# A change to a kernel

A Trainium2 kernel in raw Bass. Each change is traced through the code before it is run; then its result is given, and at the end why.

## The inputs

From the reference program:

~~~python
D_MODEL = 2048
BATCH = 1
SEQ = 512
DEPTH = 1
D_M = D_MODEL
N_M_HEADS = 8
M_V_DIM = D_M // N_M_HEADS
M_QK_DIM = M_V_DIM // 2
D_QK = N_M_HEADS * M_QK_DIM
D_G = D_MODEL
N_G_HEADS = 8
G_DIM = D_G // N_G_HEADS
D_MIX = D_M + D_G
CHUNK = 128
CONV_W = 4
EPS = 1e-6
COL_SIZES = (D_QK, D_QK, D_M, D_M, D_M, N_M_HEADS, N_M_HEADS, D_G, D_G, D_G)
D_IN = sum(COL_SIZES)
_first_inputs = first_inputs
_narrow_inputs = first_inputs
DEPTH_2 = 2
N_META = 16
D_MIX_2 = D_MODEL
CONV_W_2 = D_MIX_2 // 4
CONV_K = 31
HEAD_DIM = 64
N_HEADS = (D_MIX_2 // 2) // HEAD_DIM
N_KV = 4
GROUP = N_HEADS // N_KV
ATT_W = N_HEADS * HEAD_DIM
KV_W = N_KV * HEAD_DIM
WINDOW = 128
BLOCK = 128
ROT_DIM = HEAD_DIM // 4
ROPE_THETA = 500000.0
LRU_W = D_MIX_2 // 4
LRU_HEADS = 8
LRU_HEAD_DIM = LRU_W // LRU_HEADS
LRU_CONV_K = 4
LRU_C = 8.0
IN_WIDTHS = (CONV_W_2, CONV_W_2, CONV_W_2,
             ATT_W, KV_W, KV_W, ATT_W,
             LRU_W, LRU_W)
IN_TOTAL = sum(IN_WIDTHS)
LN_EPS = 1e-5
def setup_inputs(seed=0):
    out = dict(first_inputs(seed))
    for name, value in second_inputs(seed + 1).items():
        if name != "x":
            out[name + "_2"] = value
    return out
def setup_inputs(seed=0):
    import zlib
    import numpy as np
    out = dict(_drawn_inputs(seed))
    spreads = {}
    factors = {'ln_in_g_2': 2.855,
     'conv_dw_b_2': 8.0,
     'conv_ln_g_2': 52.567,
     'conv_ln_b_2': 53.044,
     'conv_pw_b_2': 38.531,
     'attn_sinks_2': 47.819,
     'lru_conv_b_2': 7.919,
     'lru_ba_2': 196.26,
     'lru_bx_2': 64.0,
     'ln_in_b_2': 3.76}
    for name, (base, spread) in spreads.items():
        noise = np.random.default_rng([zlib.crc32(name.encode()), seed]).standard_normal(out[name].shape)
        drawn = base * np.exp(spread * noise) if base else spread * noise
        out[name] = __import__('jax').numpy.asarray(drawn.astype(out[name].dtype))
    for name, factor in factors.items():
        out[name] = (out[name] * factor).astype(out[name].dtype)
    return out
~~~

## The kernel

This version passes the check below. Parts that the changes do not touch are left out, as marked.

~~~python
from contextlib import ExitStack
import numpy as np
import concourse.bass as bass
from concourse import mybir
F32 = mybir.dt.float32
F32R = mybir.dt.float32r
ACT = mybir.ActivationFunctionType
ALU = mybir.AluOpType
AX = mybir.AxisListType
ds = bass.ds
P = 128
D = 2048
# ... lines 13 to 15 left out
H = 8
# ... lines 17 to 25 left out
NM = 16
L = NM + S
# ... lines 28 to 32 left out
HD = 64
PAIR = HD // 4 // 2
NKV = 4
GROUP = 4
NH = NKV * GROUP
BLK = 128
# ... lines 39 to 81 left out
REAL = slice(NM, L)
# ... lines 83 to 88 left out
K_MASK = K_MASK0 + NM + BLK
K_CAUS = K_MASK + NM + 2 * BLK
K_COS = K_CAUS + NM
K_SIN = K_COS + L
K_ALL = K_SIN + L
# ... lines 94 to 113 left out
def program(nc, a, out):
# ... lines 115 to 127 left out
    with ExitStack() as ctx:
# ... lines 129 to 133 left out
            def take(self, name, shape, dt=F32):
                size = 4
                for n in shape[1:]:
                    size *= n
                t = nc.alloc_sbuf_tensor_at(name, shape, dt, offset=self.at)
                self.at += (size + 31) // 32 * 32
                assert self.at <= limit, (name, self.at - limit)
                return t
        r0 = Region(base)
        ps = Banks(ctx.enter_context(nc.psum_tensor("ps", [P, 8, 512], F32)))
# ... lines 144 to 147 left out
        ROWS_AT, SLOTS_AT = 64, 128
# ... lines 149 to 154 left out
        r0.at = wl_at + 64 + 4 * 4 * 256 * 4
        raw_at = r0.at
        raw = r0.take("w_raw", [P, 4, 4, 256])
        whb = nc.alloc_sbuf_tensor_at("w_high_blocks", [P, 4, KH, P], F32R, offset=placed(wh_at, SLOTS_AT))
        wlb = nc.alloc_sbuf_tensor_at("w_low_blocks", [P, 4, KH, P], F32R, offset=placed(wl_at, SLOTS_AT))
        wr = nc.alloc_sbuf_tensor_at("w_raw_blocks", [P, 4, KH, P], F32, offset=raw_at)
        ident = r0.take("ident", [P, P])
        ones = r0.take("ones", [P, P])
        tri_at = r0.at
# ... lines 164 to 167 left out
        at = r0.take("a_t", [P, ST, H])
        big = placed(r0.at, ROWS_AT)
        x1_at = [placed(at_, ROWS_AT) for at_ in (xh_at, xl_at)]
        assert all(v + KT * S * 4 <= at_ + KT * L * 4 for v, at_ in zip(x1_at, (xh_at, xl_at)))
        xh1 = nc.alloc_sbuf_tensor_at("x_high_rows", [P, KT, S], F32R, offset=x1_at[0])
        xl1 = nc.alloc_sbuf_tensor_at("x_low_rows", [P, KT, S], F32R, offset=x1_at[1])
        xs = nc.alloc_sbuf_tensor_at("x_scaled", [P, ST, D], F32, offset=big)
        ym_at = big + KT * S * 4
        xn = nc.alloc_sbuf_tensor_at("x_natural", [P, ST, D], F32, offset=ym_at)
# ... lines 177 to 180 left out
        yst = nc.alloc_sbuf_tensor_at("y_stage", [P, KT, S], F32, offset=big)
        acc = nc.alloc_sbuf_tensor_at("acc", [P, KT, S], F32, offset=ym_at)
        BLOCK = KH * SH * 4
        rx_ = Region(big)
        sblk, sf = {}, {}
        for n, name in ((B_S2, "s2"), (B_S1, "s1"), (B_S3, "s3")):
            hi_ = rx_.take(name + "_high", [P, KH, SH], F32R)
            sf[n] = nc.alloc_sbuf_tensor_at(name + "_sum", [P, KH, SH], F32, offset=rx_.at)
# ... lines 189 to 196 left out
        rg = Region(big + 2 * BLOCK)
# ... lines 198 to 204 left out
        assert rg.at <= big + 4 * BLOCK
        ws = nc.alloc_sbuf_tensor_at("w_spatial_natural", [P, H, P], F32, offset=big + 4 * BLOCK)
        rs = Region(big + 6 * BLOCK)
# ... lines 208 to 210 left out
        shared = rs.at
# ... lines 212 to 216 left out
        vf_at = rb.at
        vg = rb.take("v_gelu", [P, ST, DV])
        vgf = nc.alloc_sbuf_tensor_at("v_gelu_feature_major", [P, 2, S], F32, offset=vf_at)
        ug = rb.take("u_gelu", [P, 2, S])
        zg = rb.take("z_silu_g", [P, 2, S])
        s4_at = rb.at
        vn = rb.take("v_normed", [P, ST, DV])
        s4f = nc.alloc_sbuf_tensor_at("s4_sum", [P, KH, SH], F32, offset=s4_at)
# ... lines 225 to 230 left out
        assert rc.at <= work
# ... lines 232 to 235 left out
        zz_at = rc.at
        zz = rc.take("z_silu_m", [P, 2, S])
        vf = nc.alloc_sbuf_tensor_at("v_feature_major", [P, 2, S], F32, offset=zz_at)
        bc = rc.take("gate_bc", [P, 2, S])
        pj_at = rc.at
        pj = rc.take("p_tiles", [P, 5 * 256])
        sq = nc.alloc_sbuf_tensor_at("square", [P, 2, S], F32, offset=pj_at)
# ... lines 243 to 247 left out
        r2 = Region(big)
        res = r2.take("residual", [P, KT, L])
        y2_at = r2.at
        y2 = r2.take("y_layer", [P, KT, L])
        work2 = r2.at
        rr = Region(big)
        qrw = rr.take("q_roped", [P, 2, L])
        krw = rr.take("k_roped", [P, 2, L])
        v2_at = rr.at
        v2 = rr.take("v_tokens", [P, 3, L])
# ... lines 258 to 264 stand in the diff
        kshape = rr.take("shape_constants", [P, K_ALL - K_MASK])
        mas = kshape[:, 0:K_CAUS - K_MASK]
        mca = kshape[:, K_CAUS - K_MASK:K_COS - K_MASK]
        cos = kshape[:, K_COS - K_MASK:K_SIN - K_MASK]
        sin = kshape[:, K_SIN - K_MASK:K_ALL - K_MASK]
        assert rr.at <= y2_at, rr.at - y2_at
        chi = nc.alloc_sbuf_tensor_at("c_high", [P, CT, L], F32R, offset=big)
        clo = nc.alloc_sbuf_tensor_at("c_low", [P, CT, L], F32R, offset=big + CT * L * 4)
        cgt = nc.alloc_sbuf_tensor_at("c_gate_silu", [P, CT, L], F32, offset=big + 2 * CT * L * 4)
        rw = Region(work2)
        P1, PW = 2 * NM + BLK, 2 * NM + BLK + 3 * (NM + 2 * BLK)
        pb = rw.take("p_block", [P, 2, PW])
        pts = (pt0, rw.take("p_transposed_odd", [P, 7 * BLK]))
        agt = rw.take("a_gate_silu", [P, 2, L])
        cra = rw.take("c_raw", [P, TAPS - 1 + L])
        t1 = rw.take("tmp1", [P, L])
        rx = rw.take("rx_raw", [P, RTAPS + L])
        cacc = rw.take("c_partial", [P, L])
# ... lines 283 to 295 stand in the diff
        pq_g = nc.alloc_sbuf_tensor_at("product_copy_out", [P, SH], F32, offset=S3G + 2 * BLOCK + KH * P * 4)
        u2_g = nc.alloc_sbuf_tensor_at("partial_copy_out", [P, SH], F32, offset=S3G + 2 * BLOCK + KH * P * 4 + SH * 4)
        assert S3G + 2 * BLOCK + KH * P * 4 + 2 * SH * 4 <= limit
        sf_g = {n: nc.alloc_sbuf_tensor_at(f"out_sum{n}", [P, KH, SH], F32, offset=o)
                for n, o in ((B_S3, S3G + BLOCK), (B_S2, ym_at + 2 * BLOCK), (B_S1, ym_at + 3 * BLOCK), (B_S4, rn.at))}
        sblk_g = dict(sblk)
        sblk_g[B_S3] = (nc.alloc_sbuf_tensor_at("out_s3_high", [P, KH, SH], F32R, offset=S3G),
                        nc.alloc_sbuf_tensor_at("out_s3_low", [P, KH, SH], F32R, offset=S3G + BLOCK))
        mnat = nc.alloc_sbuf_tensor_at("meta_natural", [NM, D], F32, offset=rn.at)
# ... lines 305 to 313 left out
        csq = nc.alloc_sbuf_tensor_at("c_square", [P, CT, L], F32, offset=big + 3 * CT * L * 4)
        gbc = nc.alloc_sbuf_tensor_at("out_scale_bc", [P, D], F32, offset=ro.at + L * 4)
        bbc = nc.alloc_sbuf_tensor_at("out_bias_bc", [P, D], F32, offset=ro.at + L * 4 + D * 4)
        assert ro.at + L * 4 + 2 * D * 4 <= rn.at
        rn.at = (rn.at + 31) // 32 * 32
# ... lines 319 to 324 left out
        wh2 = nc.alloc_sbuf_tensor_at("w_high_last", [P, 4, 4, 256], F32R, offset=big)
        wl2 = nc.alloc_sbuf_tensor_at("w_low_last", [P, 4, 4, 256], F32R, offset=big + 4 * 4 * 256 * 4)
        assert 2 * 4 * 4 * 256 * 4 <= KT * L * 4
        htok = nc.alloc_sbuf_tensor_at("h_tokens", [P, ST, D], F32, offset=y2_at)
        def sem(name):
            return ctx.enter_context(nc.semaphore(name))
# ... lines 331 to 367 left out
        res_out = sem("res_out")
        c_last, sq_last = sem("c_last"), sem("sq_last")
        res_in = [sem(f"res_in{c}") for c in range(4)]
# ... lines 371 to 378 stand in the diff
        pt_done, pt_evac, pv_done, o_taken = sem("pt_done"), sem("pt_evac"), sem("pv_done"), sem("o_taken")
        c_taken, rw_in, r_conved, r_mm, r_act, r_act2, r_w, r_sqrt, lru_done, pads_ok = (
            sem("c_taken"), sem("rw_in"), sem("r_conved"), sem("r_mm"), sem("r_act"), sem("r_act2"), sem("r_w"), sem("r_sqrt"),
# ... lines 382 to 413 left out
        def _(sp):
# ... lines 415 to 444 left out
            with sp.Fori(PLAIN + 1, H) as h:
                for n, c in enumerate((C_VG, C_U, C_ZG)):
                    load_blocks(S_SGU + 3 * h - 3 * PLAIN + n, c + DV * h, c + DV * h + P)
            with sp.Fori(0, H) as h:
# ... lines 449 to 474 left out
            with sp.Fori(1, 8) as d:
# ... lines 476 to 505 left out
        def _(pool):
# ... lines 507 to 572 left out
            for l in range(LAYERS):
                real = l + 1 == LAYERS
                cc = REAL if real else slice(0, L)
# ... lines 576 to 580 left out
                with pool.Fori(0, NKV) as g:
                    pool.wait_ge(r_mm, 2 * NKV * l + 2 * g)
# ... lines 583 to 587 left out
                    G = NKV * l + g
# ... lines 589 to 591 left out
                    def normed(i):
# ... lines 593 to 598 left out
                        pool.tensor_tensor(p, p, small[:, 36:37].broadcast_to([P, NM + BLK]), ALU.mult).then_inc(p_first, 1)
# ... lines 600 to 626 left out
                if not real:
                    pool.wait_ge(r_conved, NKV * (l + 1))
                    parameters(l + 1)
            pool.wait_ge(lru_done, NKV * LAYERS)
# ... lines 631 to 633 left out
        def _(pe):
# ... lines 635 to 867 left out
            def norm_mean(n, q):
                c = span(n)[q]
                bank = ps[:, 4 + q, 0:c.stop - c.start]
                pe.wait_ge(ln_local, 2 * n + q + 1)
                pe.matmul(bank, early[:], dif[:, c], start=True, stop=False)
                for d in range(EARLY, KT):
                    last = pe.matmul(bank, ones[:], res[:, d, c], start=False, stop=(d == KT - 1))
                last.then_inc(ln_mean, 1)
            def norm_var(n, q):
                c = span(n)[q]
                w = c.stop - c.start
                bank = ps[:, 6 + q, 0:w]
                if n == 0:
                    pe.wait_ge(sq_last, last_squares(n, q) - LAST)
                    for d in range(LAST):
                        pe.matmul(bank, ones[:], fsq[:, d, H0 - w:H0], start=(d == 0), stop=False)
                pe.wait_ge(ln_m2, 2 * n + q + 1)
                pe.matmul(bank, ones[:], dsqs[:, c], start=(n > 0), stop=False)
                pe.wait_ge(sq_last, last_squares(n, q))
                for d in range(LAST):
                    last = pe.matmul(bank, ones[:], csl[:, d, 0:w], start=False, stop=(d == LAST - 1))
                last.then_inc(ln_mm, 1)
            def product(U, m, bank, tok, fill=None, end=None, hook=None):
                dst = ps[:, bank, 0:tok.stop - tok.start]
# ... lines 892 to 931 left out
            with pe.Fori(1, 6) as d:
                unit(U_OUT_M + d, 2 * KT, tok=slice(NM, L))
            finish(0, U_OUT_M + 6, 2 * KT, (slice(NM, H0), COLS[1]))
            def sum_features(src, n, bank, parts):
                for d in range(n):
                    for q, c in enumerate(parts):
                        last = pe.matmul(ps[:, bank + q, 0:c.stop - c.start], ones[:], src(d)[:, c],
                                         start=(d == 0), stop=(d == n - 1))
                return last
            for l in range(LAYERS):
# ... lines 942 to 961 left out
                unit(U + O_GRP, fill, wide=True, real=(real, real))
                def group(g, ending=None):
                    V = U + O_GRP + 4 * g
# ... lines 965 to 975 stand in the diff
                                pe.wait_ge(mo_ready, 2 * G)
# ... lines 977 to 987 stand in the diff
                            pe.wait_ge((p_first, p_ready)[n], A + i + 1)
                        pe.wait_ge(pt_evac, 4 * A + 4 * i + n)
                        if n == 1 and i == 2 and not real:
                            meta_queries(0)
                        c0 = NM if n == 0 else P1 + (n - 1) * (NM + 2 * BLK)
                        pe.transpose(ps[:, 6, 0:BLK], pb[:, i % 2, c0:c0 + BLK], ident[:])
                        if n > 0:
                            pe.transpose(ps[:, 6, BLK:2 * BLK], pb[:, i % 2, c0 + NM:c0 + NM + BLK], ident[:])
                            c0 += BLK
                        last = pe.transpose(ps[:, 6, 2 * BLK:3 * BLK], pb[:, i % 2, c0 + NM:c0 + NM + BLK], ident[:])
                        if n == 0 and not real:
                            last = pe.matmul(ps[:, 6, 3 * BLK:3 * BLK + NM], pb[:, i % 2, 0:BLK], ident[:, 0:NM],
                                             start=True, stop=True)
                        last.then_inc(pt_done, 1)
                    def meta_queries(c):
                        y = y2[:, ds(Y_ATT + 2 * g + c, 1), S:S + NM].squeeze(1)
                        return pe.matmul(ps[:, 6, 3 * BLK + 2 * NM:3 * BLK + 3 * NM], vm[:], y, start=True, stop=True)
                    def value_pair(c):
                        pe.wait_ge(o_taken, 2 * G + c)
                        if c == 0:
                            pe.wait_ge(vz_ready, G + 1)
                        pe.wait_ge(pt_evac, 4 * A + 8 * c + 8)
                        for b in range(ST):
                            e = min(b + 2, ST)
                            for h in range(2):
                                pe.matmul(ps[h * HD:(h + 1) * HD, 7, b * BLK:e * BLK], vz[:, b, :],
                                          pts[h][:, 2 * b * BLK:(b + e) * BLK], start=(b == 0),
# ... lines 1015 to 1026 left out
                    def recur(t):
                        if t == 0:
                            pe.wait_ge(r_conved, G + 1)
                            pe.wait_ge(rw_in, 64 * (G + 1))
                            pe.wait_ge(s_taken, 4 * A + 18)
                        else:
                            pe.wait_ge(r_act, 2 * G + 1)
# ... lines 1034 to 1054 left out
                def c_mean(n):
                    if n != 6:
                        return
                    pe.wait_ge(r_act, 2 * NKV * (l + 1))
                    pe.wait_ge(o_taken, 2 * NKV * (l + 1))
                    pe.wait_ge(c_taken, NKV * (l + 1))
                    if not real:
                        pe.wait_ge(mo_ready, 2 * NKV * (l + 1))
# ... lines 1063 to 1066 left out
                for g in range(NKV - 1):
                    group(g)
                group(NKV - 1, c_mean)
# ... lines 1070 to 1085 left out
                if not real:
                    with pe.Fori(0, 6) as d:
# ... lines 1088 to 1141 left out
        def _(act):
            passed_blocks = landed_blocks = 0
            def high(U, j):
# ... lines 1145 to 1147 left out
                act.activation(wh[:, j], raw[:, j], ACT.Copy).then_inc(hi_ready, 1)
# ... lines 1149 to 1153 left out
            def take(U, m, dst, src, fn=ACT.Copy, **kw):
                passed(U, m)
                act.activation(dst, src, fn, **kw).then_inc(evac, 1)
# ... lines 1157 to 1159 left out
            def gate_high(j):
                act.wait_ge(raw_full[j], 32)
                act.activation(wh[:, j, :, 0:2 * GW], raw[:, j, :, 0:2 * GW], ACT.Copy).then_inc(hi_ready, 1)
# ... lines 1163 to 1183 left out
            act.activation(par[:, 1, 0:ROWS1], ps[:, 1, 0:ROWS1], ACT.Copy).then_inc(par_ok, 1)
# ... lines 1185 to 1202 left out
            def high_block(s, i, slot, free):
# ... lines 1204 to 1212 left out
                act.activation(whb[:, slot], weight(s, i), ACT.Copy).then_inc(hi_ready, 1)
            def keep_p1(s, banks):
                act.wait_ge(piece_used, done(s, B_A11))
                act.wait_ge(c22, s + 1)
                act.activation(pq_at(s)[:], ps[:, banks[0], 0:SH], ACT.Copy).then_inc(pq_ok, 1)
            def keep_u2(s, banks):
                act.wait_ge(piece_used, done(s, B_S2))
                act.wait_ge(c12, s + 1)
                act.activation(u2_at(s)[:], ps[:, banks[0], 0:SH], ACT.Copy).then_inc(u2_ok, 1)
            def keep_q5(s, banks):
                act.wait_ge(piece_used, done(s, B_S1))
                act.wait_ge(c11, s + 2)
                act.activation(pq_at(s)[:], ps[:, banks[2], 0:SH], ACT.Copy).then_inc(pq_ok, 1)
# ... lines 1226 to 1234 left out
            def split_high(n, src, blocks=sblk):
                for q in range(2):
                    k = slice(4 * q, 4 * q + 4)
                    act.activation(blocks[n][0][:, k, :], src[:, k, :], ACT.Copy).then_inc(s_high, 1)
            act.sem_inc(c21, 1)
            for h in range(PLAIN):
# ... lines 1241 to 1276 left out
                if h == 0:
# ... lines 1278 to 1282 left out
                    act.activation(at[:].rearrange("p i h -> p (i h)"), ps[:, 7, 0:ST * H], ACT.Copy, scale=-1.0).then_inc(at_ok, 1)
# ... lines 1284 to 1310 left out
            def fill_piece(j, src, to, x=xh):
                for k in (4 * j, 4 * j + 2):
                    act.activation(x[:, k:k + 2, to], src[:, k:k + 2, :], ACT.Copy).then_inc(xh_done, 2)
# ... lines 1314 to 1465 left out
            def norm_mean(n, q):
                act.wait_ge(ln_mean, 2 * n + q + 1)
                c = span(n)[q]
                act.activation(mub[:, c], ps[:, 4 + q, 0:c.stop - c.start], ACT.Copy, scale=1.0 / D).then_inc(mu_ok, 1)
# ... lines 1470 to 1487 left out
            def finish(n, U, base, t, toks, K):
# ... lines 1489 to 1492 left out
                def part(s, V):
                    act.wait_ge(tmp_used, base + s + 1)
                    bank = (0, 2, 1, 3, 0, 2, 1, 3)[s]
                    take(V, s % 2, t[:, s % 2, 0:w[s // 4]], ps[:, bank, 0:w[s // 4]])
# ... lines 1497 to 1500 left out
                for m in range(2):
                    act.wait_ge(tmp_used, base + 2 + m + 1)
                    act.wait_ge(half_done, 2 * n + m + 1)
                    act.activation(t[:, m, 0:w[0]], ps[:, 1 + 2 * m, 0:w[0]], ACT.Copy).then_inc(half_evac, 1)
# ... lines 1505 to 1538 left out
            for l in range(LAYERS):
# ... lines 1540 to 1542 left out
                cc = REAL if real else slice(0, L)
                norm_mean(l, 1)
                square_last(l, 1)
                take(U + O_K, 0, krw[:, 0, COLS[0]], ps[:, 0, 0:H0])
# ... lines 1547 to 1551 left out
                take(U + O_K, 1, krw[:, 1, COLS[0]], ps[:, 2, 0:H0])
# ... lines 1553 to 1557 left out
                act.activation(v2[:, 0:2, 0:256], ps[:, 1, :].rearrange("p (b n) -> p b n", b=2), ACT.Copy)
# ... lines 1559 to 1564 left out
                take(U + O_K2, 0, krw[:, 0, COLS[1]], ps[:, 1, 0:L - H0])
                for j in range(4):
                    high(U + O_GRP, j)
                take(U + O_K2, 1, krw[:, 1, COLS[1]], ps[:, 2, 0:L - H0])
                act.wait_ge(zeros_ok, l + 1)
# ... lines 1570 to 1576 stand in the diff
                act.drain()
                act.activation(small[:, 41:45], plr(PL_LAM, CT), ACT.Abs)
                act.drain()
                act.activation(small[:, 41:45], small[:, 41:45], ACT.Exp, scale=-1.0).then_inc(lam_exp, 1)
# ... lines 1581 to 1585 left out
                def group(gp, s):
                    g = 2 * gp + s
                    V = U + O_GRP + 4 * g
                    G = NKV * l + g
# ... lines 1590 to 1596 stand in the diff
                            last = act.activation(z[:, e, 0:NM], k[:, 0:NM], ACT.Copy)
                        return last
                    def values():
                        act.wait_ge(pv_done, A)
                        for q in range(2):
                            act.activation(vz[:, 2 * q:2 * q + 2, :], v2[:, 1:3, ds(H0 * q + HD * g, HD)], ACT.Copy)
                        v = v2[0:NM, 0, ds(HD * g, HD)]
                        act.activation(vm[0:NM, 0:HD], v, ACT.Copy)
                        act.activation(vm[32:32 + NM, HD:2 * HD], v, ACT.Copy).then_inc(vz_ready, 1)
                    def exps(i):
                        act.wait_ge(att_max, A + i + 1)
                        w = NM + 2 * BLK
# ... lines 1609 to 1617 left out
                    def turned(i, n):
# ... lines 1619 to 1621 left out
                        if n == 0:
                            if i >= 2:
                                act.wait_ge(pv_done, A + i - 1)
                            if not real:
                                act.activation(y[:, S:S + NM], ps[0:NM, 6, 3 * BLK:3 * BLK + NM], ACT.Copy)
                        if n == 1 and i == 2 and not real:
                            meta_out(0)
                        act.activation(y[:, n * BLK:(n + 1) * BLK], ps[0:NM, 6, 0:BLK], ACT.Copy)
                        if n == 0:
                            act.activation(pts[i % 2][:, 0:BLK], ps[:, 6, 2 * BLK:3 * BLK], ACT.Copy).then_inc(pt_evac, 1)
                        else:
                            act.activation(pts[i % 2][:, (2 * n - 1) * BLK:(2 * n + 1) * BLK], ps[:, 6, BLK:3 * BLK], ACT.Copy)\
                               .then_inc(pt_evac, 1)
                    def meta_out(c):
                        act.wait_ge(o_taken, 2 * G + c)
                        act.activation(mo[:], ps[:, 6, 3 * BLK + 2 * NM:3 * BLK + 3 * NM], ACT.Copy).then_inc(mo_ready, 1)
                    def gate(t, dst, b):
                        act.wait_ge(r_mm, 2 * G + t + 1)
                        act.activation(two(dst), halves(4), ACT.Sigmoid, bias=pl[:, 1, ds(b - P + g, 1)]).then_inc(r_act, 1)
                    def swap_pairs(t):
# ... lines 1642 to 1648 stand in the diff
                    high(V + 1, 0)
# ... lines 1650 to 1660 stand in the diff
                    high(V + 2, 1)
                    high(V + 2, 2)
                    exps(0)
                    act.wait_ge(o_taken, 2 * G)
# ... lines 1665 to 1670 left out
                    act.wait_ge(c_gated, G + 1)
# ... lines 1672 to 1697 left out
                    act.wait_ge(c_part, G + 1)
# ... lines 1699 to 1709 left out
                    act.wait_ge(r_w, G + 1)
                    act.activation(rth[:], rth[:], ACT.Sqrt).then_inc(r_sqrt, 1)
                for gp in range(NKV // 2):
                    group(gp, 0)
                    group(gp, 1)
                act.wait_ge(lru_done, NKV * (l + 1))
# ... lines 1716 to 1719 left out
                for d in range(CT):
                    act.wait_ge(cn_c, CT * l + d + 1)
                    act.activation(csq[:, d, cc], y2[:, Y_CONV + d, cc], ACT.Square).then_inc(cn_sq, 1)
# ... lines 1723 to 1728 left out
                for d in range(CT):
                    act.wait_ge(cn_t, CT * l + d + 1)
                    act.activation(y2[:, Y_CONV + d, cc], y2[:, Y_CONV + d, cc], ACT.Silu, bias=pl[:, 1, PL_CLB - P + d:PL_CLB - P + d + 1])
                    act.drain()
                    act.activation(chi[:, d, cc], y2[:, Y_CONV + d, cc], ACT.Copy).then_inc(cn_hi, 1)
                take(C + 1, 0, cols(cgt[:, 2, :]), banks(0), ACT.Silu)
                for j in range(4):
                    high(C + 2, j)
                    if j < 3:
                        fill_piece(j, y2[:, :, cc], cc)
# ... lines 1739 to 1750 left out
                for t in range(CT):
                    act.wait_ge(y_conv, CT * l + t + 1)
                    act.activation(xh[:, Y_CONV + t, cc], y2[:, Y_CONV + t, cc], ACT.Copy).then_inc(xh_done, 1)
# ... lines 1754 to 1767 left out
            def residual_tokens(n):
                act.wait_ge(ht_done, n + 1)
                for e in range(2):
                    k = 2 * OUT_ORDER[n] + e
                    act.activation(htok[:, :, k * P:(k + 1) * P], ps[:, 4 + 2 * (n % 2) + e, :].rearrange("p (i n) -> p i n", i=ST),
                                   ACT.Copy, scale=ALPHA).then_inc(ht_evac, 1)
# ... lines 1774 to 1780 left out
            for j in range(4):
                act.wait_ge(raw_full[j], 32 * W + landed_blocks + 32)
                act.activation(wh2[:, j], raw[:, j], ACT.Copy).then_inc(hi_ready, 1)
# ... lines 1784 to 1788 left out
        def _(dve):
            passed_blocks = 0
            def low(U, j):
                dve.wait_ge(hi_ready, 4 * U + passed_blocks + j + 1)
                dve.tensor_tensor(wl[:, j], raw[:, j], f(wh[:, j]), ALU.subtract).then_inc(lo_ready, 1)
            def lows(U, js=range(4)):
                for j in js:
                    low(U, j)
# ... lines 1797 to 1837 left out
            for j in range(4):
                dve.wait_ge(hi_ready, j + 1)
                dve.tensor_tensor(wl[:, j, :, 0:2 * GW], raw[:, j, :, 0:2 * GW], f(wh[:, j, :, 0:2 * GW]), ALU.subtract).then_inc(lo_ready, 1)
            dve.wait_ge(par_ok, 1)
            for d in range(KT):
                dve.wait_ge(xh_done, d + 1)
                dve.scalar_tensor_tensor(xl1[:, d, :], ps[:, 2 + d % 6, :], par[:, 0, PR_NORM + d:PR_NORM + d + 1],
                                         f(xh1[:, d, :]), ALU.mult, ALU.subtract).then_inc(x_ready, 1)
# ... lines 1846 to 1864 left out
            def low_block(s, i, slot):
                dve.wait_ge(hi_ready, done(s, i))
                dve.tensor_tensor(wlb[:, slot], weight(s, i), f(whb[:, slot]), ALU.subtract).then_inc(lo_ready, 1)
# ... lines 1868 to 1872 left out
            def sum_3(s):
                dve.drain()
                dve.wait_ge(raw_full[3], landed(s))
                dve.scalar_tensor_tensor(w12, w12, -1.0, w22, ALU.mult, ALU.subtract).then_inc(w_summed, 1)
# ... lines 1877 to 1886 left out
            def out_22(s, banks, dst):
                dve.wait_ge(pq_ok, 2 * s + 2)
                dve.wait_ge(piece_used, done(s, B_S3))
                dve.tensor_tensor(dst, pq_at(s)[:], ps[:, banks[0], 0:SH], ALU.subtract).then_inc(c22, 1)
            def out_12(s, banks, dst):
                dve.wait_ge(u2_ok, s + 1)
                dve.wait_ge(piece_used, done(s, B_S4))
                dve.tensor_tensor(dst, ps[:, banks[2], 0:SH], u2_at(s)[:], ALU.subtract).then_inc(c12, 1)
# ... lines 1895 to 1937 left out
            def split_low(n, src, first, blocks=sblk):
                for q in range(2):
                    k = slice(4 * q, 4 * q + 4)
                    dve.wait_ge(s_high, first + q + 1)
                    dve.tensor_tensor(blocks[n][1][:, k, :], src[:, k, :], f(blocks[n][0][:, k, :]), ALU.subtract).then_inc(s_low, 1)
# ... lines 1943 to 2182 left out
            def norm_tiles(n, q, split, beside):
                c = span(n)[q]
                for d in range(KT + 2 if split else KT):
# ... lines 2186 to 2191 left out
                    if split and d >= 2:
                        e = d - 2
                        dve.wait_ge(xh_done, (3 + 3 * n + q) * KT + e + 1)
                        dve.tensor_tensor(xl[:, e, c], y2[:, e, c], f(xh[:, e, c]), ALU.subtract).then_inc(x_ready, 1)
# ... lines 2196 to 2251 left out
            for n, a_, b_, op in ((B_S3, yst[:, K1, T2], yst[:, K1, T1], ALU.subtract), (B_S2, sf_g[B_S3], yst[:, K2, T2], ALU.subtract),
                                  (B_S1, yst[:, K1, T2], yst[:, K2, T2], ALU.subtract), (B_S4, sf_g[B_S2], yst[:, K2, T1], ALU.add)):
# ... lines 2254 to 2260 left out
            for d in range(PLAIN_G):
                U = U_OUT_G + d
                if d + 1 < PLAIN_G:
                    lows(U + 1)
# ... lines 2265 to 2278 left out
            for e in range(8 - PLAIN_G):
# ... lines 2280 to 2300 left out
                low(U_OUT_M, 0)
                out_22(s, banks, tmp[:, 1, SH:S])
                low(U_OUT_M, 1)
                out_12(s, banks, tmp[:, 1, 0:SH])
                for j in range(4):
                    fill_piece(j, yst, slice(NM, L), 2 * KT)
                    if j == 1:
                        low(U_OUT_M, 2)
                        low(U_OUT_M, 3)
# ... lines 2310 to 2330 left out
            lows(U_OUT_M + 1)
# ... lines 2332 to 2334 left out
            with dve.Fori(1, 5) as d:
                lows(U_OUT_M + d + 1)
                for m in range(2):
                    add_m(d, m)
            lows(U_OUT_M + 6)
# ... lines 2340 to 2348 left out
            for l in range(LAYERS):
                U = U_LAYER + N_LAYER * l
                real = l + 1 == LAYERS
                cols, banks = shape_of(real)
                cc = REAL if real else slice(0, L)
                dve.drain()
                dve.memset(small[:, 59:60], LN_EPS)
# ... lines 2356 to 2363 stand in the diff
                lows(U + O_GRP)
                dve.wait_ge(lam_exp, l + 1)
                z, w, q, p = small[:, 41:45], small[:, 45:49], small[:, 49:53], small[:, 53:57]
                log1p(w, q, p, z)
                dve.tensor_scalar(z, plr(PL_LAM, CT), -1.0, 0.0, ALU.mult, ALU.max)
                dve.drain()
                dve.scalar_tensor_tensor(z, p, 2.0, z, ALU.mult, ALU.add)
                dve.drain()
# ... lines 2372 to 2378 stand in the diff
                    k = krw[:, m, :]
                    dve.drain()
                    dve.tensor_tensor(t1[:], swap[:, m, :], sin, ALU.mult)
# ... lines 2382 to 2388 stand in the diff
                    W3 = NM + 2 * BLK
                    ns = ST if real else ST + 1
                    def scored(i, n):
                        dve.wait_ge(s_done, 4 * A + 4 * i + n + 1)
                        w = W3 if n else NM + BLK
                        c0 = P1 + (n - 1) * W3 if n else NM
                        ins = dve.scalar_tensor_tensor(pb[:, i % 2, c0:c0 + w], ps[:, 4 + n % 2, 0:w],
                                                       float(HD) ** -0.5, mas if n else ma0[:], ALU.mult, ALU.add)
                        if n == 0 and not real:
                            ins = dve.scalar_tensor_tensor(pb[:, i % 2, 0:NM], ps[:, 4, 160:160 + NM],
                                                           float(HD) ** -0.5, mca, ALU.mult, ALU.add)
# ... lines 2400 to 2414 left out
                    def taps(a0, a1):
                        dve.drain()
                        if a0 == PTAPS:
                            dve.wait_ge(c_gated, G + 1)
                        for j in range(a0, a1):
                            wj = pl[:, 0, ds(CT * j + g, 1)]
                            tap = cra[:, j + cc.start:j + cc.stop]
                            if j == PTAPS:
                                dve.tensor_scalar(cacc[:, cc], tap, wj, pl[:, 0, ds(PL_DWB + g, 1)], ALU.mult, ALU.add)
                            else:
                                dve.scalar_tensor_tensor(cacc[:, cc], tap, wj, cacc[:, cc], ALU.mult, ALU.add)
                            dve.drain()
                    def attended(c):
                        dve.wait_ge(pv_done, A + 2 * c + 2)
                        if not real:
                            dve.wait_ge(mo_ready, 2 * G + c + 1)
                        dve.wait_ge(evac, 2 * (V + 2) + c + 1)
                        y = y2[:, ds(Y_ATT + 2 * g + c, 1), :].squeeze(1)
                        ins = dve.tensor_tensor(y[:, NM:L], ps[:, 7, :], agt[:, c, NM:L], ALU.mult)
                        if not real:
# ... lines 2435 to 2450 stand in the diff
                    scored(0, 2)
                    low(V + 2, 1)
                    scored(0, 3)
                    low(V + 2, 2)
                    scored(1, 0)
                    summed(0)
                    low(V + 2, 3)
# ... lines 2458 to 2466 left out
                    low(V + 3, 0)
                    scored(2, 2)
                    low(V + 3, 1)
                    taps(13, 14)
                    scored(2, 3)
                    low(V + 3, 2)
                    scored(3, 0)
                    summed(2)
                    low(V + 3, 3)
# ... lines 2476 to 2492 left out
                    low(V + 4, 0)
                    taps(17, 18)
                    low(V + 4, 1)
                    taps(18, 19)
                    low(V + 4, 2)
                    taps(19, 20)
                    low(V + 4, 3)
# ... lines 2500 to 2502 left out
                    dve.wait_ge(c_part, G + 1)
                    ct = y2[:, ds(Y_CONV + g, 1), :].squeeze(1)
                    dve.tensor_tensor(ct[:, cc], ct[:, cc], cacc[:, cc], ALU.add).then_inc(c_taken, 1)
                    dve.wait_ge(r_act2, G + 1)
# ... lines 2507 to 2512 left out
                    dve.wait_ge(r_sqrt, G + 1)
# ... lines 2514 to 2518 left out
                    dve.tensor_tensor(rgx[:, cc], rth[:, cc], rgs[:, cc], ALU.mult).then_inc(lru_done, 1)
                C = U + O_CG
                yc = lambda d: y2[:, Y_CONV + d, cc]
                yw = lambda d: y2[:, Y_CONV + d, :]
                dve.drain()
                lows(C + 1, range(3))
# ... lines 2525 to 2527 left out
                low(C + 1, 3)
                dve.wait_ge(cn_rt, l + 1)
                dve.reciprocal(lrb[:, cc], lrb[:, cc])
                dve.drain()
                for d in range(CT):
                    dve.scalar_tensor_tensor(yc(d), yc(d), plc(PL_CLG + d), lrb[:, cc], ALU.mult, ALU.mult).then_inc(cn_t, 1)
                for d in range(CT):
                    dve.wait_ge(cn_hi, CT * l + d + 1)
                    dve.tensor_tensor(clo[:, d, cc], yc(d), f(chi[:, d, cc]), ALU.subtract).then_inc(c_ready, 1)
                for j in range(4):
                    low(C + 2, j)
                    if j < 3:
                        fill_piece(j, y2[:, :, cc], cc, (5 + 3 * l) * KT)
# ... lines 2541 to 2544 left out
                for t in range(CT):
# ... lines 2546 to 2548 left out
                    dve.tensor_tensor(yc(t), yc(t), cgt[:, t, cc], ALU.mult).then_inc(y_conv, 1)
                    low(W + 1, t)
                for t in range(CT):
                    dve.wait_ge(xh_done, (5 + 3 * l) * KT + Y_CONV + t + 1)
                    dve.tensor_tensor(xl[:, Y_CONV + t, cc], yc(t), f(xh[:, Y_CONV + t, cc]), ALU.subtract).then_inc(x_ready, 1)
# ... lines 2554 to 2576 left out
            def add_tokens(n, i0, i1, d, e):
                w = slice(256 * d, 256 * (d + e))
                bank = ps[:, n, 0:256 * e * (i1 - i0)].rearrange("p (i n) -> p i n", i=i1 - i0)
# ... lines 2580 to 2594 left out
            for j in range(4):
                dve.wait_ge(hi_ready, 4 * W + passed_blocks + j + 1)
                dve.tensor_tensor(wl2[:, j], raw[:, j], f(wh2[:, j]), ALU.subtract).then_inc(lo_ready, 1)
# ... lines 2598 to 2615 left out
def shape_constants():
# ... lines 2617 to 2622 left out
    own = np.where(i[None, :] <= i[:, None], np.float32(0), neg)
# ... lines 2624 to 2654 left out
~~~

## The check

Each version is built for the chip and then run in the instruction-level simulator with its race detector on. The run must end, and the outputs must be finite and agree with the reference within bounds. A version can fail by a data race, a semaphore race, a deadlock, NaN or inf, wrong values, a read of memory that it has not written, or a refusal by the build. The simulator fills memory that was never written with NaN and refuses most reads of bytes that still belong to an earlier tile.

## Change 1, to the kernel above

~~~diff
--- before.py
+++ after.py
@@ -258,7 +258,7 @@
         hole = v2_at + NKV * HD * 4
         mo = nc.alloc_sbuf_tensor_at("meta_out", [P, NM], F32, offset=hole)
         vm = nc.alloc_sbuf_tensor_at("v_meta_pair", [P, P], F32, offset=hole + NM * 4)
-        kz = rr.take("k_zero_padded", [P, 2, 3, NM + 2 * BLK])
+        ks = rr.take("k_high_low", [P, 2, 3, NM + 2 * BLK], F32R)
         vz = rr.take("v_group", [P, ST, HD])
         pt0 = rr.take("p_transposed_even", [P, 7 * BLK])
         shape_at = rr.at
@@ -283,13 +283,17 @@
         wa = nc.alloc_sbuf_tensor_at("w_a_diag", [P, P], F32, offset=tri_at)
         wx = rw.take("w_x_diag", [P, P])
         ma0 = rw.take("first_mask", [P, NM + BLK])
-        swap = rw.take("swapped_pairs", [P, 2, L])
+        swr = rw.take("swapped_pairs", [P, 2, L], F32R)
+        qst = (nc.alloc_sbuf_tensor_at("q_even_heads", [P, 2, L], F32R, offset=big),
+               swr)
+        swap = swr[:].bitcast(F32)
         assert rw.at <= limit
         assert L * 4 <= PW * 4 and 3 * L * 4 <= 2 * PW * 4
         rcv = nc.alloc_sbuf_tensor_at("r_conv", [P, L], F32, offset=work2)
         rga = nc.alloc_sbuf_tensor_at("r_gate_a", [P, L], F32, offset=work2 + L * 4)
         rth = nc.alloc_sbuf_tensor_at("r_tanh", [P, L], F32, offset=work2 + 2 * L * 4)
         rgs = t1
+        roped = (t1, cacc)
         rn = Region(ro.at)
         S3G = big + 77824
         wt_g = nc.alloc_sbuf_tensor_at("w_sum_out", [P, KH, P], F32, offset=S3G + 2 * BLOCK)
@@ -371,8 +375,9 @@
         shape_in, pl_in, pl_tr, pl_ok, sink_in = (
             sem("shape_in"), sem("pl_in"), sem("pl_tr"), sem("pl_ok"), sem("sink_in"))
         rope_done, k_roped = sem("rope_done"), sem("k_roped")
-        q_swapped, k_swapped = (sem("q_swapped0"), sem("q_swapped1")), sem("k_swapped")
-        kz_ready, vz_ready, mo_ready = sem("kz_ready"), sem("vz_ready"), sem("mo_ready")
+        stack_high, stack_low = sem("stack_high"), sem("stack_low")
+        pairs_swapped = sem("pairs_swapped0"), sem("pairs_swapped1")
+        vz_ready, mo_ready = sem("vz_ready"), sem("mo_ready")
         p_first = sem("p_first")
         s_done, s_taken, att_max, att_exp, p_ready = (
             sem("s_done"), sem("s_taken"), sem("att_max"), sem("att_exp"), sem("p_ready"))
@@ -965,11 +970,11 @@
                     G = NKV * l + g
                     A = NH * l + GROUP * g
                     def score(i, n):
-                        q = qrw[:, i // 2, :]
+                        q = qst[i % 2][:, i // 2, :]
                         bank = 4 + n % 2
+                        if n == 0 and i % 2 == 0:
+                            pe.wait_ge(stack_low, 3 * G + i // 2 + 2)
                         if n == 0 and i == 0:
-                            pe.wait_ge(rope_done, 2 * G + 2)
-                            pe.wait_ge(kz_ready, G + 1)
                             pe.wait_ge(pl_ok, l + 1)
                             pe.wait_ge(r_act, 2 * G)
                             if not real:
@@ -977,11 +982,13 @@
                         pe.wait_ge(s_taken, 4 * A + 4 * i + n + 1)
                         tq = NM + n * BLK
                         w = NM + (2 if n else 1) * BLK
-                        last = pe.matmul(ps[:, bank, 0:w], q[:, tq:tq + BLK], kz[:, i % 2, max(n - 1, 0), 0:w],
-                                         start=True, stop=True)
+                        for m in range(2):
+                            last = pe.matmul(ps[:, bank, 0:w], q[:, tq:tq + BLK], ks[:, m, max(n - 1, 0), 0:w],
+                                             start=(m == 0), stop=(m == 1))
                         if n == 0 and not real:
-                            last = pe.matmul(ps[:, bank, 160:160 + NM], q[:, 0:BLK], kz[:, i % 2, 0, 0:NM],
-                                             start=True, stop=True)
+                            for m in range(2):
+                                last = pe.matmul(ps[:, bank, 160:160 + NM], q[:, 0:BLK], ks[:, m, 0, 0:NM],
+                                                 start=(m == 0), stop=(m == 1))
                         last.then_inc(s_done, 1)
                     def turn(i, n):
                         if n < 2:
@@ -1570,7 +1577,7 @@
                 act.wait_ge(evac, 2 * (U + O_K2) + 2)
                 for o in (0, PAIR, HD, HD + PAIR):
                     d = o ^ PAIR
-                    act.dma_start(swap[d:d + PAIR, :, :], krw[o:o + PAIR, :, :]).then_inc(k_swapped, 16)
+                    act.dma_start(swap[d:d + PAIR, :, :], krw[o:o + PAIR, :, :]).then_inc(pairs_swapped[0], 16)
                 act.wait_ge(pl_tr, l + 1)
                 act.activation(pl[:, 0, :], ps[:, 4, 0:P], ACT.Copy)
                 act.activation(pl[:, 1, 0:ROWS_L2], ps[:, 5, 0:ROWS_L2], ACT.Copy).then_inc(pl_ok, 1)
@@ -1590,7 +1597,7 @@
                     A = NH * l + GROUP * g
                     def keys(h):
                         k = krw[s * HD:(s + 1) * HD, ds(gp, 1), :].squeeze(1)
-                        z = kz[h * HD:(h + 1) * HD, h]
+                        z = ks[h * HD:(h + 1) * HD, 0]
                         for e in range(3):
                             act.activation(z[:, e, NM:], k[:, NM + e * BLK:NM + (e + 2) * BLK], ACT.Copy)
                         for e in range(3):
@@ -1642,7 +1649,13 @@
                         act.wait_ge(evac, 2 * V + t + 1)
                         for o in (0, PAIR, HD, HD + PAIR):
                             d = o ^ PAIR
-                            act.dma_start(swap[d:d + PAIR, t, cc], qrw[o:o + PAIR, t, cc]).then_inc(q_swapped[t], 16)
+                            act.dma_start(swap[d:d + PAIR, t, cc], qrw[o:o + PAIR, t, cc]).then_inc(pairs_swapped[t], 16)
+                    def queries(t):
+                        act.wait_ge(rope_done, 2 * G + t + 1)
+                        for h in range(2):
+                            o = h * HD
+                            last = act.activation(qst[h][o:o + HD, t, cc], roped[t][o:o + HD, cc], ACT.Copy)
+                        last.then_inc(stack_high, 1)
                     act.wait_ge(s_done, 4 * A)
                     take(V, 0, cols(qrw[:, 0, :]), banks(0))
                     swap_pairs(0)
@@ -1650,11 +1663,13 @@
                     values()
                     high(V + 1, 1)
                     keys(0)
-                    keys(1).then_inc(kz_ready, 1)
+                    keys(1).then_inc(stack_high, 1)
                     high(V + 1, 2)
                     take(V, 1, cols(qrw[:, 1, :]), banks(2))
                     swap_pairs(1)
                     high(V + 1, 3)
+                    queries(0)
+                    queries(1)
                     act.wait_ge(c_taken, G)
                     take(V + 1, 0, two(cra[:, TAPS - 1:]), halves(0))
                     high(V + 2, 0)
@@ -2356,8 +2371,6 @@
                 dve.drain()
                 lows(U + O_K2)
                 dve.memset(cra[:, 0:TAPS - 1], 0.0)
-                dve.memset(kz[HD:P, 0], 0.0)
-                dve.memset(kz[0:HD, 1], 0.0)
                 dve.memset(vm[:], 0.0)
                 dve.memset(swap[:], 0.0)
                 dve.memset(rx[:, 0:RTAPS - 1], 0.0).then_inc(zeros_ok, 1)
@@ -2372,7 +2385,7 @@
                 dve.tensor_scalar(w, z, -8.0, None, ALU.mult)
                 dve.tensor_scalar(q, z, 8.0, None, ALU.mult)
                 dve.wait_ge(shape_in, 32 * (l + 1))
-                dve.wait_ge(k_swapped, 64 * (l + 1))
+                dve.wait_ge(pairs_swapped[0], 64 * (NKV * l + l + 1))
                 dve.wait_ge(sink_in, 16 * (l + 1))
                 dve.wait_ge(res_out, 32 * (l + 1))
                 for m in range(2):
@@ -2382,7 +2395,7 @@
                     dve.tensor_tensor(k, k, cos, ALU.mult)
                     dve.drain()
                     dve.tensor_tensor(k, k, t1[:], ALU.add).then_inc(k_roped, 1)
-                with dve.Fori(0, NKV) as g:
+                for g in range(NKV):
                     V = U + O_GRP + 4 * g
                     G = NKV * l + g
                     A = NH * l + GROUP * g
@@ -2435,16 +2448,41 @@
                             ins = dve.tensor_tensor(y[:, 0:NM], mo[:], agt[:, c, 0:NM], ALU.mult)
                         ins.then_inc(o_taken, 1)
                     def rope(t):
-                        q = qrw[:, t, :]
+                        q, r = qrw[:, t, :], roped[t]
                         dve.drain()
-                        dve.wait_ge(q_swapped[t], 64 * (G + 1))
-                        dve.tensor_tensor(t1[:, cc], swap[:, t, cc], sin[:, cc], ALU.mult)
+                        dve.wait_ge(pairs_swapped[t], 64 * (G + 1 + (l + 1 if t == 0 else 0)))
+                        dve.tensor_tensor(r[:, cc], swap[:, t, cc], sin[:, cc], ALU.mult)
                         dve.tensor_tensor(q[:, cc], q[:, cc], cos[:, cc], ALU.mult)
                         dve.drain()
-                        dve.tensor_tensor(q[:, cc], q[:, cc], t1[:, cc], ALU.add).then_inc(rope_done, 1)
-                    lows(V + 1)
+                        dve.tensor_tensor(r[:, cc], q[:, cc], r[:, cc], ALU.add).then_inc(rope_done, 1)
+                    def queries(t):
+                        dve.wait_ge(stack_high, 3 * G + t + 2)
+                        for h in range(2):
+                            o, d = h * HD, (1 - h) * HD
+                            last = dve.tensor_tensor(qst[h][d:d + HD, t, cc], roped[t][o:o + HD, cc],
+                                                     f(qst[h][o:o + HD, t, cc]), ALU.subtract)
+                        last.then_inc(stack_low, 1)
+                    def keys():
+                        dve.wait_ge(stack_high, 3 * G + 1)
+                        own = slice(g % 2 * HD, g % 2 * HD + HD)
+                        k = krw[own, g // 2, :]
+                        hi_k = ks[own, 0]
+                        for h in range(2):
+                            z = ks[h * HD:(h + 1) * HD, 1]
+                            for e in range(3):
+                                dve.tensor_tensor(z[:, e, NM:], k[:, NM + e * BLK:NM + (e + 2) * BLK], f(hi_k[:, e, NM:]), ALU.subtract)
+                            for e in range(3):
+                                last = dve.tensor_tensor(z[:, e, 0:NM], k[:, 0:NM], f(hi_k[:, e, 0:NM]), ALU.subtract)
+                        last.then_inc(stack_low, 1)
+                    low(V + 1, 0)
+                    low(V + 1, 1)
+                    keys()
+                    low(V + 1, 2)
+                    low(V + 1, 3)
                     rope(0)
                     rope(1)
+                    queries(0)
+                    queries(1)
                     scored(0, 0)
                     scored(0, 1)
                     low(V + 2, 0)
~~~

### Trace

1. The diff, hunk by hunk.
 - Layout: `kz` F32 becomes `ks` F32R, same shape.
 - Layout: `swap` becomes a F32 view of F32R `swr`. `qst[0]` is placed at `big`, the address of `qrw`, and `qst[1]` is `swr`. `roped = (t1, cacc)`.
 - Semaphores: `kz_ready` and `k_swapped` go. `stack_high` and `stack_low` come. `pairs_swapped[0]` merges the k swaps and the q swaps of t=0.
 - PE: scores in banks 4 and 5 become two F32R matmuls each.
 - ACT, k swap DMAs: the semaphore changes.
 - ACT: `keys` writes `ks[:,0]`, `swap_pairs` changes semaphore, and `queries` is new and is called twice.
 - DVE: two memsets go, the k-swap threshold changes, `Fori` over g becomes a Python loop, `rope` writes `roped[t]`, and `keys` and `queries` are added.

2. Is the arithmetic complete? For h=0, rows 0:64 of `qst[0]` hold q high and rows 64:128 hold q low. For h=1, rows 64:128 hold high and rows 0:64 low. `ks[:,0]` holds k high in both halves and `ks[:,1]` k low in both. The m=0 matmul gives qh·kh + ql·kh, and m=1 gives qh·kl + ql·kl. The sum is q·k. Head i uses `qst[i % 2][:, i // 2, :]`, the same row half (high) and t as before.

3. Are all bytes of `ks` written, now that the zero memsets are gone? ACT `keys(0)` and `keys(1)` write e=0,1,2 in columns 0:16 and 16:272 of plane 0 on both halves. DVE `keys` writes the same ranges of plane 1 for h=0,1. At e=2 the source ends at 16+512=528=L. No padding is left to read.

4. Source halves: DVE uses `own = slice(g % 2 * HD, ...)`. For g=0: rows 0:64, pair 0. For g=3: rows 64:128, pair 1. ACT has s and gp with g=2*gp+s, the same pair. `ks[own, 0]` is filled because both halves get the copy. Both inputs start in one quadrant, so the two-input quadrant hazard that the Trainium skill describes under VectorE does not arise. In `queries` both inputs start at o, and only the output starts at d.

5. PSUM flags: the score pair starts with m=0 and accumulates with m=1 into `bank, 0:w` (144 or 272 columns). The meta pair then starts at 160:176 in bank 4. Its start clears the written bits of the bank, but the Trainium skill (PSUM) says that only bits and not data are cleared. The first group is already complete, so its values stay, and 0:144 does not overlap 160:176. That closes on the order of the two loops.

6. Semaphore counts. `stack_high` per group gains 1 from keys, then 1 for each query t: 3G+1, 3G+2, 3G+3. DVE waits for 3G+1 in `keys` and `3 * G + t + 2` in `queries`. `stack_low` climbs the same way. PE waits for 3G+2 at i=0 and 3G+3 at i=2. For G=0: 2 and 3; G=3: 11 and 12; first group of the next layer, G=4: 14 and 15. All are reachable, and each has a single incrementing engine.

7. `pairs_swapped[0]` gains 64 for k per layer and 64 per group. At l=0, k waits for 64, and q of g=0 waits for 64*(1+1)=128; g=3 waits for 320. At l=1, k waits for 64*(4+2)=384 and q of g=0 (G=4) for 64*(5+2)=448. Exact.

8. Can a q-swap increment meet the k wait? The q DMA of g=0 overwrites `swap[:, 0]`, which DVE reads in the k rope after that wait. The ACT lines around `k_roped` are left out, so the direct wait is unseen. Any ordering that protects that read also puts the q increments after the k wait, and the diff does not remove one. Later groups: ACT waits `s_done, 4 * A`, which PE reaches only after `stack_low`, after DVE passed its swap wait. No mixing is shown.

9. Does `qst[0]` destroy `qrw` too early? ACT `queries(t)` waits `rope_done, 2 * G + t + 1`. That increment is on the last add of `rope(t)`, the last reader of `qrw[:, t]`. The swap DMAs that read `qrw[:, t]` finished before `rope(t)` passed `pairs_swapped[t]`. While ACT writes t=0, `rope(1)` and the t=1 DMAs touch only column plane t=1, in both `qrw` and `swap`. Next group, `take(V, 0)` and both swaps come after `s_done, 4 * A`, when PE has finished reading both stacks.

10. Do `t1` and `cacc` live long enough? `rope(1)` now writes `cacc`, so `t1` keeps q of t=0. DVE `queries(1)` waits 3G+3, so ACT has read both before `taps` can write `cacc`, and `taps` begins with `dve.drain()`. `rgs` aliases `t1`; the printed ACT gate and LRU work follows `exps(0)`, whose `att_max` follows the scores, hence `stack_low`. The previous contents of `cacc` were consumed by the `c_taken` add earlier on DVE, and `rope` drains first. Unprinted Pool lines cannot be checked.

11. Same-engine reads of fresh data on DVE: `queries` reads `roped[t]` only after `stack_high`, which ACT raised after `rope_done`. The completion path covers it. `rope` has a drain between product and sum.

12. Stale values in `swap`: from g=1 on, rows 16:64 and 80:128 hold stack values instead of the zeros of the memset. `rope` multiplies them by `sin`. The construction of `sin` is left out; `ROT_DIM = 16` makes rows past 16 of a head unrotated, for which sin is 0, and the stack values are finite. The product adds zero. For the real layer, cc is 16:528, and every score operand column lies in it.

13. Does it deadlock? ACT: take(V,0), swap 0, high 0, values, high 1, keys, high 2, take(V,1), swap 1, high 3, queries 0 and 1, take(V+1,0). DVE: low 0, low 1, keys (needs ACT keys, after high 1), low 2, low 3, rope 0, rope 1 (needs swap 1), queries. ACT waits in `queries` only for rope, which needs nothing of ACT after high 3. Old PE scores also waited for both ropes, so no new circle with the fill appears in printed lines.

14. Legality: both matmul operands are F32R; DVE and ACT write F32R directly. DMA and memset write `swr` through a F32 view, so no DMA cast occurs. Every column PE reads is later rewritten by F32R output. Whether a builder check tracks rounding per tensor is unknown. `memset(swap[:])` of the next layer follows DVE's `scored` waits on `s_done`. Space is unchanged: `ks` and `swr` keep their sizes and `qst[0]` aliases.

15. No fault follows from the printed lines. The riskiest access is the ACT and DVE write of `qst[0]` over `qrw`; `act.wait_ge(rope_done, 2 * G + t + 1)` together with `s_done, 4 * A` closes it. Residual doubt lies in the unseen Pool and `sin` lines and in the F32 view of `swr`. The expectation is a pass.

Verdict before the run: it passes the check (chance of passing: 77 in 100).

### Result

The version passed the check. It also gave the right result on a Trainium2 chip.

## Why change 1 passed

A near version read memory that it had not written, or went out of bounds:

~~~text
RuntimeError: Attempt to read data for sbuf tensor swapped_pairs_139 (id: 96) accessed memory that's potentially conflicting with
  - q_odd_heads_141 (line 289, 
~~~

From that version to this one:

~~~diff
--- before.py
+++ after.py
@@ -284,8 +284,8 @@
         wx = rw.take("w_x_diag", [P, P])
         ma0 = rw.take("first_mask", [P, NM + BLK])
-        swap_at = rw.at
-        swap = rw.take("swapped_pairs", [P, 2, L])
+        swr = rw.take("swapped_pairs", [P, 2, L], F32R)
         qst = (nc.alloc_sbuf_tensor_at("q_even_heads", [P, 2, L], F32R, offset=big),
-               nc.alloc_sbuf_tensor_at("q_odd_heads", [P, 2, L], F32R, offset=swap_at))
+               swr)
+        swap = swr[:].bitcast(F32)
         assert rw.at <= limit
         assert L * 4 <= PW * 4 and 3 * L * 4 <= 2 * PW * 4
~~~

The easiest place to break is the shared storage of swapped pairs and odd-head queries. `swap_pairs` refills only rows 0:16 and 64:80. ACT and DVE `queries` write all 128 rows as `qst[1]`. From g=1 on, `rope` reads `swap[:, t, cc]` over every row, so rows 16:64 and 80:128 carry the previous group's query parts.

In the near version those rows were last written as `q_odd_heads`, a second allocation at `swap_at`, and then read as `swapped_pairs`. The message names exactly these two tensors. The rule, from the message and the check, is that most reads through one allocation are refused where the bytes were last written through another. The first refused read is likely `rope(0)` at g=1, since at g=0 the memset and the DMAs wrote through `swap`; the message does not name the instruction.

Here `swr` is the only allocation and `swap = swr[:].bitcast(F32)` is a view of it, so the owner is the same. The old values are finite, and `ROT_DIM = 16` suggests sin is 0 in those rows; its constants are left out, but the right result agrees.

`qst[0]` remains a second allocation over `qrw`. It is safe because `take(V, 0, cols(qrw[:, 0, :]), banks(0))` rewrites all rows over the columns later read, and `take(V, 1, cols(qrw[:, 1, :]), banks(2))` does the same for t=1.

The trace in hindsight. The forecast was right. Steps 6, 7, 9 and 13 carried it: the counts, the `qrw` overwrite and the cross-engine order recount correctly. Step 12 found the decisive rows but tested only their values, not which allocation owned them, so the risk shown by the near version was not closed; step 15 ranked `qst[0]` over `qrw` first instead.

Step 12 is false in "every score operand column lies in it": this holds for queries, but the keys also use `k[:, 0:NM]`, columns 0:16, outside 16:528.

Steps 8, 10 and 12 left Pool lines, the lines around `k_roped` and `sin` unseen, and step 14 left the F32 view open. The pass and the right chip result settle these for this version.

To carry over. When one storage area serves two uses and one writer refills only some rows, list the rows that a full-height read still takes from the other use. In this simulator, for most reads, those rows must either be rewritten through the allocation that is read, or belong to the same allocation, through a view such as `bitcast`, and then their old values must be harmless.
